# A change to a kernel

A Trainium2 kernel in raw Bass. Each change is traced through the code before it is run; then its result is given, and at the end why.

## The inputs

From the reference program:

~~~python
D_MODEL = 1024
BATCH = 1
SEQ = 256
DEPTH = 2
HEAD_DIM = 64
H_FOX = 4
H_DIFF = 4
H_STICK = 4
DIFF_V_DIM = 2 * HEAD_DIM
W_FOX = H_FOX * HEAD_DIM
W_DIFF_QK = 2 * H_DIFF * HEAD_DIM
W_DIFF = H_DIFF * DIFF_V_DIM
W_STICK = H_STICK * HEAD_DIM
N_BRANCH = 3
ROPE_THETA = 500000.0
ROPE_DIM = HEAD_DIM // 4
D_FF = 2816
CONV_WIDTH = 3
Q_BLOCK = 128
NORM_EPS = 1e-6
SPLITS = (W_FOX, W_FOX, W_FOX, W_DIFF_QK, W_DIFF_QK, W_DIFF, W_STICK, W_STICK, W_STICK, H_FOX, N_BRANCH * D_MODEL)
N_IN = 3 * W_FOX + 2 * W_DIFF_QK + W_DIFF + 3 * W_STICK + H_FOX + N_BRANCH * D_MODEL
kernel_name = "hybrid_fox_diff_stickbreaking_convffn"
_drawn_inputs = setup_inputs
def setup_inputs(seed: int = 0) -> dict:
    key = jax.random.key(seed)
    ks = jax.random.split(key, 20)
    f32 = jnp.float32
    nrm = lambda k, shp, s: jax.random.normal(k, shp, f32) * s
    return {
        'x': nrm(ks[0], (BATCH, SEQ, D_MODEL), 1.0),
        'attn_norm_g': 1.0 + nrm(ks[1], (DEPTH, D_MODEL), 0.02),
        'w_in': nrm(ks[2], (DEPTH, D_MODEL, N_IN), D_MODEL ** -0.5),
        'forget_bias': 2.0 + nrm(ks[3], (DEPTH, H_FOX), 0.5),
        'lam_q1': nrm(ks[4], (DEPTH, HEAD_DIM), 0.1),
        'lam_k1': nrm(ks[5], (DEPTH, HEAD_DIM), 0.1),
        'lam_q2': nrm(ks[6], (DEPTH, HEAD_DIM), 0.1),
        'lam_k2': nrm(ks[7], (DEPTH, HEAD_DIM), 0.1),
        'diff_subln_g': 1.0 + nrm(ks[8], (DEPTH, DIFF_V_DIM), 0.02),
        'w_br_fox': nrm(ks[9], (DEPTH, W_FOX, D_MODEL), W_FOX ** -0.5),
        'w_br_diff': nrm(ks[10], (DEPTH, W_DIFF, D_MODEL), W_DIFF ** -0.5),
        'w_br_stick': nrm(ks[11], (DEPTH, W_STICK, D_MODEL), W_STICK ** -0.5),
        'w_out': nrm(ks[12], (DEPTH, D_MODEL, D_MODEL), D_MODEL ** -0.5),
        'ffn_norm_g': 1.0 + nrm(ks[13], (DEPTH, D_MODEL), 0.02),
        'w_up': nrm(ks[14], (DEPTH, D_MODEL, 2 * D_FF), D_MODEL ** -0.5),
        'conv_w': nrm(ks[15], (DEPTH, CONV_WIDTH, 2 * D_FF), CONV_WIDTH ** -0.5),
        'conv_b': nrm(ks[16], (DEPTH, 2 * D_FF), 0.02),
        'w_down': nrm(ks[17], (DEPTH, D_FF, D_MODEL), D_FF ** -0.5),
        'final_norm_g': 1.0 + nrm(ks[18], (D_MODEL,), 0.02),
    }
def setup_inputs(seed=0):
    import zlib
    import numpy as np
    out = dict(_drawn_inputs(seed))
    spreads = {}
    factors = {'diff_subln_g': 5.201, 'ffn_norm_g': 2.912, 'conv_b': 2.925, 'final_norm_g': 2.908}
    for name, (base, spread) in spreads.items():
        noise = np.random.default_rng([zlib.crc32(name.encode()), seed]).standard_normal(out[name].shape)
        drawn = base * np.exp(spread * noise) if base else spread * noise
        out[name] = __import__('jax').numpy.asarray(drawn.astype(out[name].dtype))
    for name, factor in factors.items():
        out[name] = (out[name] * factor).astype(out[name].dtype)
    return out
~~~

## The kernel

This version passes the check below. Parts that the changes do not touch are left out, as marked.

~~~python
import math
import concourse.bass as bass
import numpy as np
from concourse import mybir
# ... lines 5 to 10 stand in the diff
P = 128
D = 1024
S = 256
DEPTH = 2
HD = 64
MT = S // P
KC = D // P
COLS = 512
PIECE = 2 * COLS
RING = 6
QKV = 3072
QKV_BLOCKS = QKV // COLS
GATE_BLOCKS = 3 * D // COLS
OUT_BLOCKS = D // COLS
D_FF = 2816
STEPS = D_FF // (2 * P)
PER_BLOCK = 4
P_GATES = PER_BLOCK * QKV_BLOCKS
P_BRANCH = P_GATES + PER_BLOCK * GATE_BLOCKS
P_OUT = P_BRANCH + PER_BLOCK * OUT_BLOCKS
P_FFN = P_OUT + PER_BLOCK * OUT_BLOCKS
PIECES = P_FFN + 6 * STEPS
# ... lines 33 to 38 stand in the diff
G_ATTN, G_FFN, WF, FBIAS, SUBLN, NOW = 0, 8, 16, 48, 52, 180
CONV = NOW
PARAMS = CONV + 16 * STEPS
LAMS = 4 * HD
O_STICK, O_DIFF, O_FOX = 0, 256, 768
LAM_INIT = [0.8 - 0.6 * math.exp(-0.3 * l) for l in range(DEPTH)]
QUARTERS = [(0, 0), (0, 1), (1, 0), (1, 1), (0, 2), (0, 3), (1, 2), (1, 3)]
TICKS = 8 * 3
# ... lines 47 to 53 stand in the diff
class Tally:
    def __init__(self, sem):
        self.sem, self.base, self.n = sem, 0, 0
    def link(self, eng, ins):
        ins.then_inc(self.sem, 1)
        self.n += 1
        eng.wait_ge(self.sem, self.base + self.n)
    def enter(self, i, per_turn):
        kept = (self.base, self.n)
        self.base, self.n = self.base + self.n + i * per_turn, 0
        return kept
    def leave(self, kept, turns, per_turn):
        assert self.n == per_turn, (self.n, per_turn)
        self.base, self.n = kept[0], kept[1] + turns * per_turn
def build(nc, x_in, stream, params, lam_rows, rope_in, g_final, out):
    def sb(name, shape, dt=F32):
        return nc.alloc_sbuf_tensor(name, shape, dt)
    def sem(name):
        return nc.alloc_semaphore(name)
# ... lines 73 to 76 left out
    a_hi = sb("a_hi", [P, KC, S], F32R)
    a_lo = sb("a_lo", [P, KC, S], F32R)
    b_hi = sb("b_hi", [P, KC, S], F32R)
    b_lo = sb("b_lo", [P, KC, S], F32R)
    qkv = sb("qkv", [P, MT, QKV])
    gates = sb("gates", [P, MT, 3 * D])
    rows = sb("rows", [P, MT, D])
# ... lines 84 to 87 left out
    wf_hi = sb("wf_hi", [P, 4 * KC], F32R)
    wf_lo = sb("wf_lo", [P, 4 * KC], F32R)
    rope = sb("rope", [P, 2, 64])
    staged = sb("staged", [P, 2, 2 * MT * P])
    turned = sb("turned", [P, 2, 4 * P])
# ... lines 93 to 109 stand in the diff
    later_bf = sb("later_bf", [P, P], BF16)
    later = sb("later", [P, P])
    tri_ones = sb("tri_ones", [P, 2 * P])
    ones_later = sb("ones_later", [P, 2 * P])
    neg_from = sb("neg_from", [P, 2 * P])
    zero_bf = sb("zero_bf", [P, COLS], BF16)
# ... lines 116 to 125 stand in the diff
        return ps[3 + 2 * (unit % 2) + c]
    raw_landed = [sem(f"raw_landed{i}") for i in range(RING)]
    landed_uses = [len(range(i, PIECES, RING)) for i in range(RING)]
# ... lines 129 to 135 stand in the diff
    lam_sums = sem("lam_sums")
    lam_exps = sem("lam_exps")
    ident_ready = sem("ident_ready")
# ... lines 139 to 145 stand in the diff
    r_row_ready = sem("r_row_ready")
    norm_hi = sem("norm_hi")
    norm_lo = sem("norm_lo")
    now_ready = sem("now_ready")
# ... lines 150 to 155 stand in the diff
    logf_ready = sem("logf_ready")
# ... lines 157 to 169 left out
    stick_exps = sem("stick_exps")
# ... lines 171 to 178 stand in the diff
    o_lo = sem("o_lo")
# ... lines 180 to 191 left out
    h_ready = sem("h_ready")
# ... lines 193 to 199 stand in the diff
    pool_step = Tally(sem("pool_step"))
# ... lines 201 to 206 left out
    block = nc.Block()
# ... lines 208 to 215 stand in the diff
                .then_inc(raw_landed[slot], 16)
        with sp.Fori(0, DEPTH) as l:
            for k in range(RING):
# ... lines 219 to 222 left out
            for k in range(PIECES % RING):
                n = PIECES - PIECES % RING + k
                load(l, n, k, l * PIECES + n + 1)
# ... lines 226 to 232 stand in the diff
    def _(pool):
        g = nc.gpsimd
        pool_step.link(pool, g.memset(ident[:], 0.0))
# ... lines 236 to 238 left out
        cut(ident[:], ALU.not_equal, 1.0, 1, -1).then_inc(ident_ready, 1)
# ... lines 240 to 246 stand in the diff
        cut(ident_bf[:], ALU.not_equal, 1.0, 1, -1)
        cut(mask_bf[:], ALU.is_ge, NEG, 1, -1)
# ... lines 249 to 253 left out
        def stage(u, unit, q_col):
            pool.wait_ge(unit_turned, unit + 1)
            dst = staged[:, u % 2, :].rearrange("p (a m n) -> p a m n", a=2, m=MT)
# ... lines 257 to 271 left out
        def keep_later(tile):
            d = diagonals(tile)
# ... lines 274 to 280 stand in the diff
            stage(SB, unit + SB, STICK + P * i).then_inc(unit_staged, 1)
# ... lines 282 to 285 left out
        def merge(l, j, m):
# ... lines 287 to 289 left out
            g.tensor_tensor(rows[:, m, j * COLS:(j + 1) * COLS], stick, fox, ALU.add).then_inc(mixed_ready, 1)
        def step_taps(l, s, par):
            pool.wait_ge(conv_done, 2 * (l * STEPS + s) + 2)
# ... lines 293 to 295 left out
        with pool.Fori(0, DEPTH) as l:
# ... lines 297 to 300 left out
            with pool.Fori(0, 2) as i:
                kept_turn = pool_step.enter(i, 4)
# ... lines 303 to 311 left out
                    step_taps(l, 2 * i + k + 1, (k + 1) % 2)
# ... lines 313 to 318 stand in the diff
        def round_piece(l, n, slot, r, free=None):
# ... lines 320 to 339 stand in the diff
                kc = 2 * i + k
# ... lines 341 to 352 stand in the diff
        def softmax_exp(l, i, u, c):
# ... lines 354 to 356 left out
            for q, (lo, hi) in enumerate(((0, P), (P, 3 * P))):
                col = 2 * c + q
                ins = a.activation(prob[:, u % 2, c, lo:hi], sc[:, lo:hi], ACT.Exp,
                                   bias=stats[:, u % 2, 0, col:col + 1],
                                   accum_out=stats[:, u % 2, 1, col:col + 1])
# ... lines 362 to 378 left out
        def round_pair(ready, value, bank, dst, i, done):
            act.wait_ge(ready, value)
            a.activation(pair(dst, i), ps[bank][:], ACT.Copy).then_inc(done, 1)
        def conv_begin(l, s, par, p):
            act.wait_ge(up_read, 4 + 2 * (STEPS * l + s) + p + 1)
            if p == 0:
                act.wait_ge(taps_ready, STEPS * l + s + 1)
            for g in range(2):
                c = 4 * (2 * p + g)
                ins = a.activation(conv[:, par, p, g, :], hidden[:, p, g, :], ACT.Identity,
                                   scale=taps[:, par, c + 2:c + 3], bias=taps[:, par, c + 3:c + 4])
            ins.then_inc(conv_begun, 1)
        def gate_tanh(l, s, par, p):
            act.wait_ge(conv_done, 4 + 2 * (STEPS * l + s) + p + 1)
            a.activation(squash[:, par, p, :], conv[:, par, p, 0, :], ACT.Tanh, scale=0.5).then_inc(tanh_done, 1)
        def round_h(l, s, par, p):
            act.wait_ge(h_ready, 2 * (STEPS * l + s) + p + 1)
            a.activation(a_hi[:, 2 * par + p, :], conv[:, par, p, 0, :], ACT.Copy).then_inc(h_hi, 1)
        def finish_step(l, s, par, j):
            if j == 0:
                gate_tanh(l, s, par, 1)
            if j == 1:
# ... lines 401 to 415 left out
                    gate_tanh(l, s, par, 0)
# ... lines 417 to 438 stand in the diff
                    B = 3 * i + b
# ... lines 440 to 447 stand in the diff
            act_step.link(act, a.activation(logf[:, 1, :], logf[:, 0, :], ACT.Abs))
# ... lines 449 to 455 stand in the diff
                        if tick == turn:
# ... lines 457 to 469 left out
                                    read_prob(k + c, u, c)
# ... lines 471 to 493 stand in the diff
                    a.activation(g, g, ACT.Tanh, scale=0.5).then_inc(gates_ready, 1)
# ... lines 495 to 499 left out
                for k in range(2, PER_BLOCK):
                    ahead(l, P_BRANCH + PER_BLOCK * j + k)
            ahead(l, P_OUT)
# ... lines 503 to 518 stand in the diff
            mlp_step(l, 0, 0, (P_FFN, 0, 0, 4))
# ... lines 520 to 522 left out
            for s in (STEPS - 2, STEPS - 1):
                mlp_step(l, s, s % 2, (P_FFN + 4 + 6 * (s - 1), 0, 0, 6))
# ... lines 525 to 533 stand in the diff
        def rest(l, n, slot):
            dve.wait_ge(hi_ready, l * PIECES + n + 1)
            v.tensor_tensor(w_lo[:, slot, :], raw[:, slot, :], w_hi[:, slot, :].bitcast(F32), ALU.subtract) \
                .then_inc(split_done, 1)
        def ahead(l, used, i=0, per=0):
# ... lines 539 to 558 stand in the diff
                kc = 2 * i + k
                ins = v.scalar_tensor_tensor(out=lo[:, kc, :], in0=ps[banks[i]][:, k * S:(k + 1) * S],
                                             scalar=now[:, gain + kc:gain + kc + 1],
                                             in1=hi[:, kc, :].bitcast(F32), op0=ALU.mult, op1=ALU.subtract)
            ins.then_inc(norm_lo, 1)
        def rest_pair(ready, value, bank, hi, lo, i, done):
            dve.wait_ge(ready, value)
            v.tensor_tensor(pair(lo, i), ps[bank][:], pair(hi, i).bitcast(F32), ALU.subtract).then_inc(done, 1)
# ... lines 567 to 581 left out
        def softmax_scale(l, i, u, c):
# ... lines 583 to 586 left out
            if u != FX and c == 1:
                dve_step.link(dve, v.tensor_scalar(r, r, lam[:, 7:8], None, ALU.mult))
                for q, (lo, hi) in enumerate(parts):
                    ins = v.scalar_tensor_tensor(out=prob[:, u % 2, 0, lo:hi], in0=prob[:, u % 2, 1, lo:hi],
# ... lines 591 to 598 left out
            else:
                dve_step.link(dve, ins)
        def subln_square(l, i):
# ... lines 602 to 619 stand in the diff
            dve.wait_ge(stick_logs, 4 * l + 2 * i + c + 1)
            v.scalar_tensor_tensor(out=prob_t[:, 0, c, :], in0=score_bank(0, c)[:, 0:384], scalar=0.0,
                                   in1=prob[:, 0, c, :], op0=ALU.max, op1=ALU.add).then_inc(stick_softplus, 1)
        def scale_hidden(l, s, par, p, piece):
            dve.wait_ge(piece_used, RING + PIECES * l + piece + 2 * p + 2)
            dve.wait_ge(r_row_ready, l + 1)
            v.tensor_tensor(hidden[:, p], ps[2 * par + p][:].rearrange("p (g t) -> p g t", g=2),
                            r_row[:].unsqueeze(1).broadcast_to([P, 2, S]), ALU.mult).then_inc(up_read, 1)
        def conv_finish(l, s, par, p):
            dve.wait_ge(conv_begun, 2 * (STEPS * l + s) + p + 1)
            for tap in (1, 0):
                back = 2 - tap
                for g in range(2):
                    c = 4 * (2 * p + g)
                    y = conv[:, par, p, g, back:S]
                    ins = v.scalar_tensor_tensor(out=y, in0=hidden[:, p, g, 0:S - back],
# ... lines 636 to 640 left out
        def gate_value(l, s, par, p):
            dve.wait_ge(tanh_done, 2 * (STEPS * l + s) + p + 1)
            t, gate, value = squash[:, par, p, :], conv[:, par, p, 0, :], conv[:, par, p, 1, :]
            dve_step.link(dve, v.scalar_tensor_tensor(out=t, in0=t, scalar=1.0, in1=gate, op0=ALU.add, op1=ALU.mult))
            v.tensor_tensor(gate, t, value, ALU.mult).then_inc(h_ready, 1)
        def rest_h(l, s, par, p):
            dve.wait_ge(h_hi, 2 * (STEPS * l + s) + p + 1)
            v.tensor_tensor(a_lo[:, 2 * par + p, :], conv[:, par, p, 0, :], a_hi[:, 2 * par + p, :].bitcast(F32),
                            ALU.subtract).then_inc(h_lo, 1)
        def finish_step(l, s, par, j):
            if j == 0:
                gate_value(l, s, par, 0)
# ... lines 653 to 669 left out
        def add_out(ready, value, bank, m, j, done):
            dve.wait_ge(ready, value)
            part = x[:, m, j * COLS:(j + 1) * COLS]
            v.scalar_tensor_tensor(out=part, in0=ps[bank][:], scalar=0.5, in1=part,
                                   op0=ALU.mult, op1=ALU.add).then_inc(done, 1)
# ... lines 675 to 694 stand in the diff
            v.tensor_tensor(wf_lo[:], now[:, WF:WF + 4 * KC], wf_hi[:].bitcast(F32), ALU.subtract) \
# ... lines 696 to 699 left out
            v.tensor_reduce(lam[:, 0:2], products, AX.X, ALU.add).then_inc(lam_sums, 1)
# ... lines 701 to 711 left out
            for m in range(MT):
                ins = v.scalar_tensor_tensor(out=logf[:, 0, 4 * m:4 * m + 4], in0=ps[OUT_BANK][:, 4 * m:4 * m + 4],
# ... lines 714 to 744 left out
            for j in range(OUT_BLOCKS):
                for m in range(MT):
# ... lines 747 to 749 left out
                    for b in range(3):
                        if m == 0:
                            dve.wait_ge(branch_ready, 6 * l + 3 * j + b + 1)
                        else:
                            dve.wait_ge(piece_used, RING + PIECES * l + P_BRANCH + PER_BLOCK * j + (1, 3, 4)[b])
                        v.scalar_tensor_tensor(out=gated[m][b], in0=gate_cols(m, j)[:, 2 - b, :], scalar=1.0,
# ... lines 756 to 766 stand in the diff
            ahead(l, P_OUT + 1)
            for i in (2, 3):
# ... lines 769 to 788 stand in the diff
                kept_turn = dve_step.enter(i, 8)
# ... lines 790 to 796 left out
            for k, (j, m) in enumerate(((0, 0), (0, 1), (1, 0), (1, 1))):
                if k < 3:
                    add_out(down_ready, 3 * l + k + 1, 4 + 2 * m + j, m, j, x_ready)
# ... lines 800 to 810 stand in the diff
        def product(out_ap, left, right, start, stop):
            (lh, ll), (rh, rl) = left, right
            t.matmul(out_ap, lh, rh, start=start, stop=False, skip_group_check=True)
            t.matmul(out_ap, lh, rl, start=False, stop=False, skip_group_check=True)
            return t.matmul(out_ap, ll, rh, start=False, stop=stop, skip_group_check=True)
        def left_of(act_pair, kc, m):
            return [z[:, kc, m * P:(m + 1) * P] for z in act_pair]
        def right_of(slot, k):
            return [z[:, slot, k * COLS:(k + 1) * COLS] for z in (w_hi, w_lo)]
        def quarter(l, n, slot, act_pair, bank, m, i):
            if m == 0:
                pe.wait_ge(split_done, RING + PIECES * l + n + 1)
            for k in range(2):
                ins = product(bank[:], left_of(act_pair, 2 * i + k, m), right_of(slot, k),
                              start=(i == 0 and k == 0), stop=(i == 3 and k == 1))
            if m == 1:
                ins.then_inc(piece_used, 1)
            elif i == 3:
                ins.then_inc(half_ready, 1)
        def turn_rows(src, i, bank, done):
            for k in range(2):
                for m in range(MT):
# ... lines 833 to 838 stand in the diff
                ins = t.transpose(ps[QK_BANK][:, b * P:(b + 1) * P], staged[:, u % 2, b * P:(b + 1) * P], ident[:])
# ... lines 840 to 843 left out
        def add(out_ap, left, right, start=False, stop=False):
            return t.matmul(out_ap, left, right, start=start, stop=stop, skip_group_check=True)
# ... lines 846 to 925 left out
        def up(l, s, par, slots, piece):
            for j in range(4):
                if j % 2 == 0:
                    pe.wait_ge(up_read, 2 * (STEPS * l + s) + j // 2 + 1)
                pe.wait_ge(split_done, RING + PIECES * l + piece + j + 1)
                chunk(l, s, par, j, range(KC), slots[j]).then_inc(piece_used, 1)
        def spread_factor(l):
            pe.wait_ge(r_ready, 2 * l + 2)
# ... lines 934 to 937 left out
        def first_up(l, n2, slots):
            for j in range(4):
                pe.wait_ge(split_done, RING + PIECES * l + P_FFN + j + 1)
                for i in range(2):
# ... lines 942 to 947 stand in the diff
                        pe.wait_ge(norm_lo, 4 * n2 + i + 1)
                    last = chunk(l, 0, 0, j, (2 * i, 2 * i + 1), slots[j])
                last.then_inc(piece_used, 1)
                if j == 1:
                    spread_factor(l)
        def down(l, s, par, slots, piece, final=False):
# ... lines 954 to 978 stand in the diff
                    for m, i in QUARTERS:
                        if i == 0:
# ... lines 981 to 993 stand in the diff
                for tick in range(TICKS):
                    for u, (first, score, third, value) in enumerate(UNIT_TICKS):
# ... lines 996 to 1003 left out
                    b = tick // 8
# ... lines 1005 to 1011 stand in the diff
            pe.wait_ge(diff_ready, 2 * l + 2)
            turn_rows(o_all, 1, O_BANKS[1], o_turned)
            turn_rows(o_all, 2, O_BANKS[2], o_turned)
            pe.wait_ge(out_read, UNITS * (l + 1))
            turn_rows(o_all, 3, O_BANKS[3], o_turned)
            for j in range(OUT_BLOCKS):
# ... lines 1018 to 1024 stand in the diff
            for half in range(2):
                for j in range(OUT_BLOCKS):
                    for m in range(MT):
# ... lines 1028 to 1035 left out
                        for i in (2 * half, 2 * half + 1):
                            if j == 0 and m == 0:
# ... lines 1038 to 1044 stand in the diff
                add(ps[4 + b][:], zero_bf[:, 0:P], zero_bf[:], start=True)
            with pe.Fori(0, 4) as turn:
# ... lines 1047 to 1082 left out
    conv = np.concatenate([conv_w, conv_b[None]], axis=0)
    conv = conv.reshape(4, 2, STEPS, 2, P).transpose(4, 2, 3, 1, 0).reshape(P, 16 * STEPS)
# ... lines 1085 to 1116 left out
~~~

## The check

Each version is built for the chip and then run in the instruction-level simulator with its race detector on. The run must end, and the outputs must be finite and agree with the reference within bounds. A version can fail by a data race, a semaphore race, a deadlock, NaN or inf, wrong values, a read of memory that it has not written, or a refusal by the build. The simulator fills memory that was never written with NaN and refuses most reads of bytes that still belong to an earlier tile. The race detector takes semaphore waits and drains, with what follows from them, as order. Queue order serves between TensorE's matmuls and transposes, except in the row-tile case below; on another engine it does not order a compute instruction's write after an earlier compute instruction's read, whatever the distance. It also counts as data races, when nothing orders them, two engines on one PSUM bank and 32-partition quadrant, reads included; two matmuls from different row tiles of one tiling mode into one bank and quadrant; and two Pool instructions in which different Q7 cores both read or both write the same 16 partitions, the cores being counted from each operand's start partition. A wait on an engine's compute instruction covers its earlier compute instructions. Most reads of SBUF or PSUM bytes last written under another tensor's name are refused, padding included.

## Change 1, to the kernel above

~~~diff
--- before.py
+++ after.py
@@ -5,6 +5,7 @@
 F32 = mybir.dt.float32
 F32R = mybir.dt.float32r
 BF16 = mybir.dt.bfloat16
+I32 = mybir.dt.int32
 ALU = mybir.AluOpType
 ACT = mybir.ActivationFunctionType
 AX = mybir.AxisListType
@@ -33,6 +34,7 @@
 HALVES = QKV_BLOCKS + GATE_BLOCKS + OUT_BLOCKS
 EPS = 1e-6
 NEG = -1e30
+READ_AT_START = 6
 UNITS = 8
 STICK, FOX, DIFF = 0, 256, 1536
 V_STICK, V_FOX, V_DIFF = 1024, 1280, 2560
@@ -47,7 +49,7 @@
 D0, D1, SB, FX = range(4)
 UNIT_TICKS = [(2, 4, 8, 10), (7, 9, 13, 15), (11, 13, 17, 20), (15, 17, 21, 23)]
 SUBLN_TICK = 18
-IN_TURN = 2 * 4 + 2 + 6
+IN_TURN = 2 * 4 + 2 + 3 + 10
 SOFT = {D0: 0, D1: 1, FX: 2}
 TURNS = {D0: 0, D1: 1, FX: 2}
 SPLIT_TICKS = [3, 5, 7, 9, 11, 13, 15, 17, 19, 21, 23, 24]
@@ -93,17 +95,16 @@
     prob = sb("prob", [P, 2, 2, 384])
     prob_t = rows[:, :, 0:768].rearrange("p u (c n) -> p u c n", c=2)
     square = rows[:, :, 768:D]
+    f_row = square[0:4, 1, :]
     decay = sb("decay", [P, 2, 3 * P])
     logf = sb("logf", [P, 3, 8])
     stats = sb("stats", [P, 2, 3, 4])
-    norm = sb("norm", [P, 5, 8])
-    rinv = sb("rinv", [P, 8])
+    norm = sb("norm", [P, 4, 4])
     r_tok = sb("r_tok", [P, 4])
     r_row = sb("r_row", [P, S])
     lam_in = sb("lam_in", [P, DEPTH, LAMS])
     lam_first = sb("lam_first", [P, DEPTH, 2])
     lam = sb("lam", [P, 8])
-    eps = sb("eps", [P, 2])
     ident = sb("ident", [P, P])
     ident_bf = sb("ident_bf", [P, P], BF16)
     mask_bf = sb("mask_bf", [P, P], BF16)
@@ -116,10 +117,12 @@
     conv = gates[:, 0, 0:2048].rearrange("p (s c g t) -> p s c g t", s=2, c=2, g=2)
     squash = gates[:, 1, 0:1024].rearrange("p (s c t) -> p s c t", s=2, c=2)
     g_fin = gates[:, 1, 2048:3072]
+    unused = (gates[:, 1, 1024:2048], gates[:, 0, 2048:3072])
     hidden = gates[:, 0, 2048:3072].rearrange("p (c g t) -> p c g t", c=2, g=2)
     gated = [[qkv[:, m, b * COLS:(b + 1) * COLS] for b in range(3)] for m in range(MT)]
     ps = [nc.alloc_psum_tensor(f"bank{b}", [P, COLS], F32) for b in range(8)]
     QK_BANK, OUT_BANK = 2, 7
+    QKV_BANKS = ((0, 1), (6, 7), (4, 5))
     ATTN_BANKS, FFN_BANKS = (2, 3, 4, 5), (6, 7, 4, 5)
     O_BANKS, MIXED_BANKS = (2, 3, 4, 7), (0, 1, 4, 5)
     def score_bank(unit, c):
@@ -129,7 +132,7 @@
     hi_ready = sem("hi_ready")
     split_done = sem("split_done")
     piece_used = sem("piece_used")
-    x_loaded = sem("x_loaded")
+    x_loaded = [sem(f"x_loaded{j}") for j in range(2)]
     params_loaded = sem("params_loaded")
     g_loaded = sem("g_loaded")
     consts_ready = sem("consts_ready")
@@ -139,7 +142,6 @@
     x_ready = sem("x_ready")
     mix_added = sem("mix_added")
     squares_ready = sem("squares_ready")
-    guess_ready = sem("guess_ready")
     x_turned = sem("x_turned")
     r_ready = sem("r_ready")
     r_spread = sem("r_spread")
@@ -150,6 +152,8 @@
     half_ready = sem("half_ready")
     block_read = sem("block_read")
     wf_ready = sem("wf_ready")
+    f_summed = sem("f_summed")
+    f_copied = sem("f_copied")
     f_ready = sem("f_ready")
     f_biased = sem("f_biased")
     f_logs = sem("f_logs")
@@ -171,8 +175,6 @@
     decay_ready = sem("decay_ready")
     unit_done = sem("unit_done")
     out_read = sem("out_read")
-    subln_squares = sem("subln_squares")
-    subln_guess = sem("subln_guess")
     diff_ready = sem("diff_ready")
     o_turned = sem("o_turned")
     o_hi = sem("o_hi")
@@ -193,7 +195,9 @@
     h_hi = sem("h_hi")
     h_lo = sem("h_lo")
     down_ready = sem("down_ready")
-    y_ready = sem("y_ready")
+    xg_ready = sem("xg_ready")
+    r_last = sem("r_last")
+    y_ready = [sem(f"y_ready{m}") for m in range(MT)]
     y_stored = sem("y_stored")
     act_step = Tally(sem("act_step"))
     dve_step = Tally(sem("dve_step"))
@@ -208,8 +212,10 @@
     block.__enter__()
     @block.sync
     def _(sp):
-        sp.dma_start(x[:, 0, :], x_in[0:P, :]).then_inc(x_loaded, 16)
-        sp.dma_start(x[:, 1, :], x_in[P:S, :]).then_inc(x_loaded, 16)
+        for j in range(2):
+            sp.dma_start(x[:, :, j * COLS:(j + 1) * COLS],
+                         x_in.rearrange("(m p) n -> p m n", p=P)[:, :, j * COLS:(j + 1) * COLS]) \
+                .then_inc(x_loaded[j], 16)
         def load(l, n, slot, free):
             sp.wait_ge(split_done, free)
             sp.dma_start(raw[:, slot, :], stream[bass.ds(l * PIECES + n, 1)].rearrange("a p n -> (a p) n")) \
@@ -226,7 +232,7 @@
         sp.wait_ge(mix_added, 4 * DEPTH)
         sp.dma_start(g_fin, g_final.partition_broadcast(P)).then_inc(g_loaded, 16)
         for m in range(MT):
-            sp.wait_ge(y_ready, m + 1)
+            sp.wait_ge(y_ready[m], 1)
             sp.dma_start(out[m * P:(m + 1) * P, :], rows[:, m, :]).then_inc(y_stored, 16)
         sp.wait_ge(y_stored, 16 * MT)
     @block.gpsimd
@@ -240,7 +246,7 @@
         for l in range(DEPTH):
             g.memset(lam_first[:, l, 0:1], -LAM_INIT[l])
             g.memset(lam_first[:, l, 1:2], 1.0 - LAM_INIT[l])
-        for tile, value in ((eps, EPS), (ident_bf, 0.0), (mask_bf, 0.0), (later_bf, 0.0), (later, 1.0),
+        for tile, value in ((ident_bf, 0.0), (mask_bf, 0.0), (later_bf, 0.0), (later, 1.0),
                             (tri_ones, 1.0), (ones_later, 1.0), (neg_from, -1.0), (zero_bf, 0.0)):
             last = g.memset(tile[:], value)
         pool_step.link(pool, last)
@@ -274,7 +280,7 @@
             return g.tensor_tensor(d, d, later[:].unsqueeze(1).broadcast_to([P, 2, P]), ALU.mult)
         def attention_turn(l, i):
             unit = UNITS * l + 4 * i
-            pool.wait_ge(block_read, 2 + 2 * ((QKV_BLOCKS + GATE_BLOCKS) * l + QKV_BLOCKS))
+            pool.wait_ge(block_read, READ_AT_START + 2 * ((QKV_BLOCKS + GATE_BLOCKS) * l + QKV_BLOCKS))
             for u in (D0, D1):
                 pool_step.link(pool, stage(u, unit + u, DIFF + 2 * P * i + P * u))
                 rotate(u).then_inc(unit_staged, 1)
@@ -313,6 +319,13 @@
             for s in (STEPS - 2, STEPS - 1):
                 step_taps(l, s, s % 2)
             pool_step.leave(kept, DEPTH, per_layer)
+        pool.wait_ge(g_loaded, 16)
+        for j in range(2):
+            cols = slice(j * COLS, (j + 1) * COLS)
+            pool.wait_ge(x_ready, 4 * DEPTH + 2 * j + 2)
+            for m in range(MT):
+                ins = g.tensor_tensor(rows[:, m, cols], x[:, m, cols], g_fin[:, cols], ALU.mult)
+        ins.then_inc(xg_ready, 1)
     @block.scalar
     def _(act):
         a = nc.scalar
@@ -320,20 +333,19 @@
             act.wait_ge(raw_landed[slot], 16 * (l * landed_uses[slot] + r + 1))
             act.wait_ge(piece_used, l * PIECES + n + 1 if free is None else free)
             a.activation(w_hi[:, slot, :], raw[:, slot, :], ACT.Copy).then_inc(hi_ready, 1)
+        def first_piece(l, k):
+            before = PIECES - PIECES % RING + k - (0 if k < PIECES % RING else RING)
+            round_piece(l, k, k, 0, free=RING + l * PIECES - (PIECES - before - 1))
         def ahead(l, used, i=0, per=0):
             n = used + RING
             if n < PIECES:
                 round_piece(l, n + i * per, n % RING, n // RING + i * (per // RING))
-        def norm_stats(n, ready, value):
+        def norm_stats(j, ready, value):
             act.wait_ge(ready, value)
             for m in range(MT):
-                last = a.activation(rows[:, m, :], x[:, m, :], ACT.Square, accum_out=norm[:, 0, m:m + 1])
+                last = a.activation(unused[j][:, m * COLS:(m + 1) * COLS], x[:, m, j * COLS:(j + 1) * COLS], ACT.Square,
+                                    accum_out=norm[:, 0, MT * j + m:MT * j + m + 1])
             last.then_inc(squares_ready, 1)
-        def norm_guess(n):
-            act.wait_ge(squares_ready, n + 1)
-            act_step.link(act, a.activation(norm[:, 2, 0:MT], norm[:, 0, 0:MT], ACT.Ln, bias=eps[:, 0:1],
-                                            scale=1.0 / D))
-            a.activation(norm[:, 3, 0:MT], norm[:, 2, 0:MT], ACT.Exp, scale=-0.5).then_inc(guess_ready, 1)
         def norm_round(n, i, banks, dst, gain):
             act.wait_ge(x_turned, 4 * n + i + 1)
             for k in range(2):
@@ -341,12 +353,12 @@
                 ins = a.activation(dst[:, kc, :], ps[banks[i]][:, k * S:(k + 1) * S], ACT.Copy,
                                    scale=now[:, gain + kc:gain + kc + 1])
             ins.then_inc(norm_hi, 1)
-        def read_block(l, b, m, piece, dst, factor):
+        def read_block(l, b, m, bank, piece, dst, factor):
             if m == 0:
                 act.wait_ge(half_ready, HALVES * l + b + 1)
             else:
                 act.wait_ge(piece_used, RING + PIECES * l + piece + PER_BLOCK)
-            a.activation(dst, ps[m][:], ACT.Copy, scale=r_tok[:, factor + m:factor + m + 1]).then_inc(block_read, 1)
+            a.activation(dst, ps[bank][:], ACT.Copy, scale=r_tok[:, factor + m:factor + m + 1]).then_inc(block_read, 1)
         def read_turned(unit, u):
             act.wait_ge(unit_turned, 2 + unit + 1)
             a.activation(turned[:, u % 2, :], ps[QK_BANK][:], ACT.Copy).then_inc(turned_ready, 1)
@@ -417,22 +429,25 @@
         act.dma_start(all_params[:], params).then_inc(params_loaded, 16)
         act.dma_start(rope[:], rope_in).then_inc(params_loaded, 16)
         act.dma_start(lam_in[:], lam_rows.partition_broadcast(P)).then_inc(params_loaded, 16)
-        act.sem_inc(block_read, 2)
+        act.sem_inc(block_read, READ_AT_START)
         with act.Fori(0, DEPTH) as l:
-            per_layer = 1 + 2 + 2 * 5 + 1
+            per_layer = 2 + 2 * 4
             kept = act_step.enter(l, per_layer)
             n1, n2 = 2 * l, 2 * l + 1
+            first_piece(l, 0)
+            first_piece(l, 1)
+            act.wait_ge(now_ready, l + 1)
+            norm_round(n1, 0, ATTN_BANKS, a_hi, G_ATTN)
+            norm_round(n1, 1, ATTN_BANKS, a_hi, G_ATTN)
+            norm_stats(0, x_ready, 4 * l + 2)
+            first_piece(l, 2)
+            norm_round(n1, 2, ATTN_BANKS, a_hi, G_ATTN)
+            norm_round(n1, 3, ATTN_BANKS, a_hi, G_ATTN)
+            first_piece(l, 3)
+            norm_stats(1, x_ready, 4 * l + 4)
+            first_piece(l, 4)
+            first_piece(l, 5)
             a.preload_act_table_set("natural_log_exp_and_others")
-            round_piece(l, 0, 0, 0, free=l * PIECES + RING)
-            act.wait_ge(now_ready, l + 1)
-            for k in range(4):
-                norm_round(n1, k, ATTN_BANKS, a_hi, G_ATTN)
-                if k < 3:
-                    round_piece(l, k + 1, k + 1, 0, free=l * PIECES + RING)
-            norm_stats(n1, x_ready, 4 * l + 4)
-            round_piece(l, 4, 4, 0, free=l * PIECES + RING)
-            norm_guess(n1)
-            round_piece(l, 5, 5, 0, free=l * PIECES + RING)
             act.wait_ge(r_ready, n1 + 1)
             with act.Fori(0, 2) as i:
                 for b in range(3):
@@ -440,8 +455,11 @@
                     for j in range(PER_BLOCK):
                         ahead(l, PER_BLOCK * b + j, i, 3 * PER_BLOCK)
                         if j >= 2:
-                            read_block(l, B, j - 2, PER_BLOCK * B, qkv[:, j - 2, bass.ds(B * COLS, COLS)],
+                            m = j - 2
+                            read_block(l, B, m, QKV_BANKS[b][m], PER_BLOCK * B, qkv[:, m, bass.ds(B * COLS, COLS)],
                                        2 if b == 0 else 0)
+            act.wait_ge(f_summed, l + 1)
+            a.activation(f_row[:], ps[OUT_BANK][0:4, 0:S], ACT.Copy).then_inc(f_copied, 1)
             act.wait_ge(lam_sums, l + 1)
             a.activation(lam[:, 2:4], lam[:, 0:2], ACT.Exp).then_inc(lam_exps, 1)
             act.wait_ge(f_biased, l + 1)
@@ -449,7 +467,7 @@
             act_step.link(act, a.activation(logf[:, 1, :], logf[:, 1, :], ACT.Exp, scale=-1.0))
             a.activation(logf[:, 1, :], logf[:, 1, :], ACT.Ln, bias=1.0).then_inc(f_logs, 1)
             with act.Fori(0, 2) as i:
-                kept_turn = act_step.enter(i, 5)
+                kept_turn = act_step.enter(i, 4)
                 unit = UNITS * l + 4 * i
                 for tick in range(TICKS + 1):
                     for u, (turn, score, third, values) in enumerate(UNIT_TICKS):
@@ -471,23 +489,17 @@
                         if tick == values:
                             col = (O_DIFF + 2 * P * i, O_DIFF + 2 * P * i + P, O_STICK + P * i, O_FOX + P * i)[u]
                             read_out(unit + u, col)
-                    if tick == SUBLN_TICK:
-                        act.wait_ge(subln_squares, 2 * l + i + 1)
-                        act_step.link(act, a.activation(norm[:, 2, 0:4], norm[:, 0, 0:4], ACT.Ln,
-                                                        bias=eps[:, 0:1], scale=1.0 / (2 * HD)))
-                        a.activation(norm[:, 3, 0:4], norm[:, 2, 0:4], ACT.Exp, scale=-0.5) \
-                            .then_inc(subln_guess, 1)
                     if tick % 8 in (6, 0) and tick:
                         b, m = (tick - 1) // 8, int(tick % 8 == 0)
                         B = QKV_BLOCKS + 3 * i + b
-                        read_block(l, B, m, PER_BLOCK * B, gates[:, m, bass.ds((3 * i + b) * COLS, COLS)], 0)
+                        read_block(l, B, m, m, PER_BLOCK * B, gates[:, m, bass.ds((3 * i + b) * COLS, COLS)], 0)
                     for j in range(3 * PER_BLOCK):
                         if SPLIT_TICKS[j] == tick:
                             ahead(l, P_GATES + j, i, 3 * PER_BLOCK)
-                act_step.leave(kept_turn, 2, 5)
-            a.preload_act_table_set("exp_and_others")
+                act_step.leave(kept_turn, 2, 4)
             for i in range(4):
                 round_pair(o_turned, 4 * l + i + 1, O_BANKS[i], b_hi, i, o_hi)
+            a.preload_act_table_set("exp_and_others")
             for j in range(OUT_BLOCKS):
                 for m in range(MT):
                     g = gate_cols(m, j)
@@ -503,16 +515,15 @@
             ahead(l, P_OUT + 1)
             for i in (2, 3):
                 round_pair(mixed_turned, 4 * l + i + 1, 2 + i, a_hi, i, mixed_hi)
-            for k in range(2, 7):
+            for k in range(2, 6):
                 ahead(l, P_OUT + k)
-                if k >= 5:
-                    norm_round(n2, k - 5, FFN_BANKS, b_hi, G_FFN)
+            norm_stats(0, mix_added, 4 * l + 2)
+            norm_round(n2, 0, FFN_BANKS, b_hi, G_FFN)
+            norm_round(n2, 1, FFN_BANKS, b_hi, G_FFN)
+            ahead(l, P_OUT + 6)
             norm_round(n2, 2, FFN_BANKS, b_hi, G_FFN)
             norm_round(n2, 3, FFN_BANKS, b_hi, G_FFN)
-            norm_stats(n2, mix_added, 4 * l + 4)
-            a.preload_act_table_set("natural_log_exp_and_others")
-            norm_guess(n2)
-            a.preload_act_table_set("exp_and_others")
+            norm_stats(1, mix_added, 4 * l + 4)
             ahead(l, P_OUT + 7)
             act.wait_ge(r_spread, l + 1)
             a.activation(r_row[:], ps[6][:, 0:S], ACT.Copy).then_inc(r_row_ready, 1)
@@ -525,9 +536,11 @@
             for j in range(3):
                 finish_step(l, STEPS - 1, (STEPS - 1) % 2, j)
             act_step.leave(kept, DEPTH, per_layer)
-        a.preload_act_table_set("natural_log_exp_and_others")
-        norm_stats(2 * DEPTH, x_ready, 4 * DEPTH + 4)
-        norm_guess(2 * DEPTH)
+        norm_stats(0, x_ready, 4 * DEPTH + 2)
+        norm_stats(1, x_ready, 4 * DEPTH + 4)
+        act.wait_ge(r_last, 1)
+        act.wait_ge(xg_ready, 1)
+        a.activation(rows[:, 0, :], rows[:, 0, :], ACT.Copy, scale=norm[:, 2, 0:1]).then_inc(y_ready[0], 1)
     @block.vector
     def _(dve):
         v = nc.vector
@@ -539,20 +552,27 @@
             n = used + RING
             if n < PIECES:
                 rest(l, n + i * per, n % RING)
-        def newton(cols):
-            guess, mean, t = norm[:, 3, 0:cols], norm[:, 1, 0:cols], norm[:, 4, 0:cols]
-            dve_step.link(dve, v.tensor_tensor(t, guess, guess, ALU.mult))
-            dve_step.link(dve, v.tensor_tensor(t, t, mean, ALU.mult))
-            dve_step.link(dve, v.tensor_scalar(t, t, -0.5, 1.5, ALU.mult, ALU.add))
-            dve_step.link(dve, v.tensor_tensor(rinv[:, 0:cols], guess, t, ALU.mult))
+        def inverse_root(cols):
+            mean, y, t = norm[:, 1, 0:cols], norm[:, 2, 0:cols], norm[:, 3, 0:cols]
+            dve_step.link(dve, v.tensor_scalar(y.bitcast(I32), mean.bitcast(I32), -0.5, float(0x5F3759DF),
+                                               ALU.mult, ALU.add))
+            for _ in range(3):
+                dve_step.link(dve, v.tensor_tensor(t, y, mean, ALU.mult))
+                dve_step.link(dve, v.scalar_tensor_tensor(out=t, in0=t, scalar=-0.5, in1=y, op0=ALU.mult, op1=ALU.mult))
+                last = v.scalar_tensor_tensor(out=y, in0=t, scalar=1.5, in1=y, op0=ALU.add, op1=ALU.mult)
+                if _ < 2:
+                    dve_step.link(dve, last)
+            return last
         def norm_factor(n):
-            dve.wait_ge(squares_ready, n + 1)
-            dve_step.link(dve, v.tensor_scalar(norm[:, 1, 0:MT], norm[:, 0, 0:MT], 1.0 / D, EPS, ALU.mult, ALU.add))
-            dve.wait_ge(guess_ready, n + 1)
-            newton(MT)
-        def keep_factor():
-            v.tensor_copy(r_tok[:, 0:MT], rinv[:, 0:MT])
-            v.tensor_scalar(r_tok[:, MT:2 * MT], rinv[:, 0:MT], HD ** -0.5, None, ALU.mult).then_inc(r_ready, 1)
+            dve.wait_ge(squares_ready, 2 * n + 2)
+            mean = norm[:, 1, 0:MT]
+            dve_step.link(dve, v.tensor_tensor(mean, norm[:, 0, 0:MT], norm[:, 0, MT:2 * MT], ALU.add))
+            dve_step.link(dve, v.tensor_scalar(mean, mean, 1.0 / D, EPS, ALU.mult, ALU.add))
+            return inverse_root(MT)
+        def keep_factor(n):
+            dve_step.link(dve, norm_factor(n))
+            v.tensor_copy(r_tok[:, 0:MT], norm[:, 2, 0:MT])
+            v.tensor_scalar(r_tok[:, MT:2 * MT], norm[:, 2, 0:MT], HD ** -0.5, None, ALU.mult).then_inc(r_ready, 1)
         def norm_rest(n, i, banks, hi, lo, gain):
             dve.wait_ge(norm_hi, 4 * n + i + 1)
             for k in range(2):
@@ -602,18 +622,15 @@
             dve.wait_ge(out_read, UNITS * l + 4 * i + D1 + 1)
             both = o_all[:, :, bass.ds(O_DIFF + 2 * P * i, 2 * P)]
             dve_step.link(dve, v.tensor_tensor(square, both, both, ALU.mult))
-            v.tensor_reduce(norm[:, 0, 0:4].rearrange("p (m h) -> p m h", m=MT),
-                            square.rearrange("p m (h n) -> p m h n", h=2), AX.X, ALU.add).then_inc(subln_squares, 1)
+            dve_step.link(dve, v.tensor_reduce(norm[:, 0, :].rearrange("p (m h) -> p m h", m=MT),
+                                               square.rearrange("p m (h n) -> p m h n", h=2), AX.X, ALU.add))
         def subln_scale(l, i):
-            dve.wait_ge(subln_squares, 2 * l + i + 1)
-            dve_step.link(dve, v.tensor_scalar(norm[:, 1, 0:4], norm[:, 0, 0:4], 1.0 / (2 * HD), EPS,
-                                               ALU.mult, ALU.add))
-            dve.wait_ge(subln_guess, 2 * l + i + 1)
-            newton(4)
+            dve_step.link(dve, v.tensor_scalar(norm[:, 1, :], norm[:, 0, :], 1.0 / (2 * HD), EPS, ALU.mult, ALU.add))
+            dve_step.link(dve, inverse_root(4))
             for m in range(MT):
                 for h in range(2):
                     o = o_all[:, m, bass.ds(O_DIFF + 2 * P * i + P * h, P)]
-                    ins = v.scalar_tensor_tensor(out=o, in0=o, scalar=rinv[:, 2 * m + h:2 * m + h + 1],
+                    ins = v.scalar_tensor_tensor(out=o, in0=o, scalar=norm[:, 2, 2 * m + h:2 * m + h + 1],
                                                  in1=now[:, SUBLN:SUBLN + P], op0=ALU.mult, op1=ALU.mult)
             ins.then_inc(diff_ready, 1)
         def softplus(l, i, c):
@@ -675,20 +692,23 @@
         dve.sem_inc(split_done, RING)
         dve.sem_inc(conv_done, 4)
         dve.sem_inc(up_read, 4)
-        dve.wait_ge(x_loaded, 16 * MT)
-        dve.sem_inc(x_ready, 4)
+        for j in range(2):
+            dve.wait_ge(x_loaded[j], 16)
+            dve.sem_inc(x_ready, 2)
         with dve.Fori(0, DEPTH) as l:
             n1, n2 = 2 * l, 2 * l + 1
-            per_layer = 5 + 4 + 2 * IN_TURN + 5 + 2 * 2 * STEPS
+            per_layer = 12 + 4 + 2 * IN_TURN + 12 + 2 * 2 * STEPS
             kept = dve_step.enter(l, per_layer)
             dve.wait_ge(now_ready, l + 1)
+            norm_rest(n1, 0, ATTN_BANKS, a_hi, a_lo, G_ATTN)
             rest(l, 0, 0)
-            for i in range(4):
-                norm_rest(n1, i, ATTN_BANKS, a_hi, a_lo, G_ATTN)
-                if i < 3:
-                    rest(l, i + 1, i + 1)
-            norm_factor(n1)
-            keep_factor()
+            norm_rest(n1, 1, ATTN_BANKS, a_hi, a_lo, G_ATTN)
+            rest(l, 1, 1)
+            norm_rest(n1, 2, ATTN_BANKS, a_hi, a_lo, G_ATTN)
+            rest(l, 2, 2)
+            norm_rest(n1, 3, ATTN_BANKS, a_hi, a_lo, G_ATTN)
+            rest(l, 3, 3)
+            keep_factor(n1)
             rest(l, 4, 4)
             rest(l, 5, 5)
             dve_step.link(dve, v.tensor_copy(wf_hi[:], now[:, WF:WF + 4 * KC]))
@@ -756,11 +776,11 @@
                                                in1=ps[2 + 3 * m + b][:], op0=ALU.add, op1=ALU.mult) \
                             .then_inc(branch_read, 1)
                     if m == 0:
-                        ahead(l, P_BRANCH + PER_BLOCK * j)
-                        ahead(l, P_BRANCH + PER_BLOCK * j + 1)
                         if j == 1:
                             for i in range(2):
                                 rest_pair(mixed_hi, 4 * l + i + 1, i, a_hi, a_lo, i, mixed_lo)
+                        ahead(l, P_BRANCH + PER_BLOCK * j)
+                        ahead(l, P_BRANCH + PER_BLOCK * j + 1)
                 for k in range(2, PER_BLOCK):
                     ahead(l, P_BRANCH + PER_BLOCK * j + k)
             ahead(l, P_OUT)
@@ -769,20 +789,20 @@
                 rest_pair(mixed_hi, 4 * l + i + 1, 2 + i, a_hi, a_lo, i, mixed_lo)
             out_half = HALVES * l + QKV_BLOCKS + GATE_BLOCKS
             out_used = RING + PIECES * l + P_OUT
-            for k in (2, 3, 4):
-                ahead(l, P_OUT + k)
+            ahead(l, P_OUT + 2)
+            ahead(l, P_OUT + 3)
             add_out(half_ready, out_half + 1, 0, 0, 0, mix_added)
             add_out(piece_used, out_used + 6, 1, 1, 0, mix_added)
+            ahead(l, P_OUT + 4)
             ahead(l, P_OUT + 5)
+            add_out(half_ready, out_half + 2, 2, 0, 1, mix_added)
             norm_rest(n2, 0, FFN_BANKS, b_hi, b_lo, G_FFN)
-            ahead(l, P_OUT + 6)
-            add_out(half_ready, out_half + 2, 2, 0, 1, mix_added)
+            add_out(piece_used, out_used + 8, 3, 1, 1, mix_added)
             norm_rest(n2, 1, FFN_BANKS, b_hi, b_lo, G_FFN)
-            add_out(piece_used, out_used + 8, 3, 1, 1, mix_added)
             norm_rest(n2, 2, FFN_BANKS, b_hi, b_lo, G_FFN)
             norm_rest(n2, 3, FFN_BANKS, b_hi, b_lo, G_FFN)
-            norm_factor(n2)
-            keep_factor()
+            ahead(l, P_OUT + 6)
+            keep_factor(n2)
             ahead(l, P_OUT + 7)
             mlp_step(l, 0, 0, (P_FFN, 0, 0, 4))
             with dve.Fori(0, 4) as i:
@@ -800,11 +820,10 @@
                 else:
                     add_out(piece_used, RING + PIECES * (l + 1), 4 + 2 * m + j, m, j, x_ready)
             dve_step.leave(kept, DEPTH, per_layer)
-        norm_factor(2 * DEPTH)
-        dve.wait_ge(g_loaded, 16)
-        for m in range(MT):
-            v.scalar_tensor_tensor(out=rows[:, m, :], in0=x[:, m, :], scalar=rinv[:, m:m + 1], in1=g_fin,
-                                   op0=ALU.mult, op1=ALU.mult).then_inc(y_ready, 1)
+        norm_factor(2 * DEPTH).then_inc(r_last, 1)
+        dve.wait_ge(r_last, 1)
+        dve.wait_ge(xg_ready, 1)
+        v.tensor_scalar(rows[:, 1, :], rows[:, 1, :], norm[:, 2, 1:2], None, ALU.mult).then_inc(y_ready[1], 1)
     @block.tensor
     def _(pe):
         t = nc.tensor
@@ -833,6 +852,10 @@
                     ins = t.transpose(ps[bank][:, k * S + m * P:k * S + (m + 1) * P],
                                       src[:, m, (2 * i + k) * P:(2 * i + k + 1) * P], ident[:])
             ins.then_inc(done, 1)
+        def turn_x(ready, value, pairs, banks):
+            pe.wait_ge(ready, value)
+            for i in pairs:
+                turn_rows(x, i, banks[i], x_turned)
         def turn_unit(unit, u):
             pe.wait_ge(unit_staged, unit + 1)
             for b in range(4):
@@ -942,6 +965,8 @@
                     if j == 0:
                         pe.wait_ge(norm_lo, 4 * n2 + i + 1)
                     chunk(l, 0, 0, j, (2 * i, 2 * i + 1), slots[j])
+                if j == 0:
+                    turn_x(mix_added, 4 * l + 4, (2, 3), FFN_BANKS)
             for j in range(4):
                 for i in (2, 3):
                     if j == 0:
@@ -954,25 +979,26 @@
             for p in range(2):
                 pe.wait_ge(h_lo, 2 * (STEPS * l + s) + p + 1)
                 pe.wait_ge(split_done, RING + PIECES * l + piece + p + 1)
+                ending = final and p == 1
                 for k, (j, m) in enumerate(((0, 0), (0, 1), (1, 0), (1, 1))):
+                    if ending and k == 3:
+                        turn_x(x_ready, 4 * (l + 1) + 2, (0, 1), ATTN_BANKS)
                     ins = product(ps[4 + 2 * m + j][:], left_of((a_hi, a_lo), 2 * par + p, m),
-                                  right_of(slots[p], j), start=False, stop=final and p == 1)
-                    if final and p == 1 and k < 3:
+                                  right_of(slots[p], j), start=False, stop=ending)
+                    if ending and k < 3:
                         ins.then_inc(down_ready, 1)
                 ins.then_inc(piece_used, 1)
+            if final:
+                turn_x(x_ready, 4 * (l + 1) + 4, (2, 3), ATTN_BANKS)
         def slots_from(n, count):
             return [(n + k) % RING for k in range(count)]
-        def turn_x(ready, value, pairs, banks):
-            pe.wait_ge(ready, value)
-            for i in pairs:
-                turn_rows(x, i, banks[i], x_turned)
         pe.sem_inc(piece_used, RING)
         pe.sem_inc(unit_turned, 2)
         pe.wait_ge(ident_ready, 1)
+        turn_x(x_ready, 2, (0, 1), ATTN_BANKS)
+        turn_x(x_ready, 4, (2, 3), ATTN_BANKS)
         with pe.Fori(0, DEPTH) as l:
             n1, n2 = 2 * l, 2 * l + 1
-            turn_x(x_ready, 4 * l + 2, (0, 1), ATTN_BANKS)
-            turn_x(x_ready, 4 * l + 4, (2, 3), ATTN_BANKS)
             with pe.Fori(0, 2) as turn:
                 for b in range(3):
                     B = 3 * turn + b
@@ -981,13 +1007,18 @@
                             pe.wait_ge(block_read, 2 * ((QKV_BLOCKS + GATE_BLOCKS) * l + B) + m + 1)
                         if m == 0 and b == 0:
                             pe.wait_ge(norm_lo, 4 * n1 + i + 1)
-                        quarter(l, PER_BLOCK * B + i, (PER_BLOCK * b + i) % RING, (a_hi, a_lo), ps[m], m, i)
+                        quarter(l, PER_BLOCK * B + i, (PER_BLOCK * b + i) % RING, (a_hi, a_lo), ps[QKV_BANKS[b][m]],
+                                m, i)
             pe.wait_ge(wf_ready, l + 1)
+            pe.wait_ge(block_read, 2 * ((QKV_BLOCKS + GATE_BLOCKS) * l + QKV_BLOCKS) + 2)
+            for kc in range(KC):
+                ins = product(ps[OUT_BANK][0:4, 0:S], [z[:, 4 * kc:4 * kc + 4] for z in (wf_hi, wf_lo)],
+                              [z[:, kc, :] for z in (a_hi, a_lo)], start=(kc == 0), stop=(kc == KC - 1))
+            ins.then_inc(f_summed, 1)
+            pe.wait_ge(f_copied, l + 1)
             for m in range(MT):
-                for kc in range(KC):
-                    ins = product(ps[OUT_BANK][:, 4 * m:4 * m + 4], left_of((a_hi, a_lo), kc, m),
-                                  [z[:, 4 * kc:4 * kc + 4] for z in (wf_hi, wf_lo)],
-                                  start=(kc == 0), stop=(kc == KC - 1))
+                ins = add(ps[OUT_BANK][:, 4 * m:4 * m + 4], f_row[:, m * P:(m + 1) * P], ident[0:4, 0:4],
+                          start=True, stop=True)
             ins.then_inc(f_ready, 1)
             pe.wait_ge(consts_ready, 1)
             with pe.Fori(0, 2) as turn:
@@ -1005,7 +1036,7 @@
                     m, i = QUARTERS[tick % 8]
                     B = 3 * turn + b
                     if i == 0:
-                        pe.wait_ge(block_read, 2 * ((QKV_BLOCKS + GATE_BLOCKS) * l + QKV_BLOCKS + B) + m + 1)
+                        pe.wait_ge(block_read, 4 + 2 * ((QKV_BLOCKS + GATE_BLOCKS) * l + QKV_BLOCKS + B) + m + 1)
                     quarter(l, P_GATES + PER_BLOCK * B + i, (PER_BLOCK * b + i) % RING, (a_hi, a_lo), ps[m], m, i)
             pe.wait_ge(out_read, UNITS * l + 4 + SB + 1)
             turn_rows(o_all, 0, O_BANKS[0], o_turned)
@@ -1018,7 +1049,7 @@
                 for k, (m, i) in enumerate(QUARTERS):
                     if j == 1 and k == 4:
                         pe.wait_ge(mixed_ready, 4 * l + 2)
-                        pe.wait_ge(block_read, 2 + 2 * (QKV_BLOCKS + GATE_BLOCKS) * (l + 1))
+                        pe.wait_ge(block_read, READ_AT_START + 2 * (QKV_BLOCKS + GATE_BLOCKS) * (l + 1))
                         for pair_ in (0, 1):
                             turn_rows(rows, pair_, MIXED_BANKS[pair_], mixed_turned)
                     branch(l, j, m, i)
@@ -1038,7 +1069,6 @@
                                 pe.wait_ge(mixed_lo, 4 * l + i + 1)
                             n = P_OUT + 4 * half + 2 * j + i % 2
                             quarter(l, n, n % RING, (a_hi, a_lo), ps[2 * j + m], m, i)
-            turn_x(mix_added, 4 * l + 4, (2, 3), FFN_BANKS)
             first_up(l, n2, slots_from(P_FFN, 4))
             pe.wait_ge(r_row_ready, l + 1)
             for b in range(4):
~~~

### Trace

1. Hunks in order.
   - Constants: `I32`, `READ_AT_START = 6`, `IN_TURN` 16 to 23.
   - Buffers: `f_row` inside `square`, `norm` [P,4,4], `rinv` and `eps` gone, `unused` over `gates`, `QKV_BANKS = ((0, 1), (6, 7), (4, 5))`.
   - Semaphores: `x_loaded` and `y_ready` become lists; `f_summed`, `f_copied`, `xg_ready`, `r_last` are new; the guess and subln ones go.
   - SP: x is loaded by column halves.
   - Pool: no eps memset, new `block_read` value, the final x*g product.
   - ACT: `first_piece`, halved `norm_stats`, bank argument of `read_block`, copy of `f_row`, table preloads moved, scaling of row block 0.
   - DVE: `inverse_root`, new per-layer counts, reordered rests, scaling of row block 1.
   - PE: `turn_x` moved into `first_up` and `down`, banks for QKV, transposed forget product, new `block_read` waits.

2. Tally counts. `inverse_root` links 1 + 3*3 - 1 = 9 and returns the last instruction. `keep_factor` gives 2 + 9 + 1 = 12, matching the two 12s in `per_layer`. Subln: square 2, scale 1 + 9 + 1 = 11, together 13 = 3 + 10, so `IN_TURN` = 23 agrees. ACT loses one link per turn (5 to 4) and one per guess (1 + 2 + 10 + 1 to 2 + 8). These close.

3. Inverse root values. The int32 mean is converted to fp32, times -0.5 plus 0x5F3759DF, and written as int32. The Trainium skill says integers are exact only below 2^24, so the seed loses low bits, which three Newton steps absorb. Each step is y*(1.5 - 0.5*mean*y*y). Correct.

4. `norm_stats` targets. `unused[1]` is the `hidden` region. Could a scratch write hit live data? At layer start it waits `x_ready` 4l+4, which DVE gives after its last conv work. In the FFN part `scale_hidden` waits `r_row_ready`, an ACT increment after both stats. `g_fin` is gates[:,1,2048:3072], disjoint from both scratch halves. `squares_ready` rises 2 per norm, and `2 * n + 2` matches. Closed.

5. `first_piece`. PIECES = 64 + 66 = 130, 130 % 6 = 4. For k=0, before = 126 and free = 6 + 130l - 3: piece 126 used. For k=3, before = 129, free = 6 + 130l. For k=4, before = 124, free = 6 + 130l - 5. Each waits for the slot's last user. Slots close.

6. But the old first wait, `free=l * PIECES + RING`, also stood before `norm_round(n1, 0, ...)`. Does anything replace it for `a_hi`? In the final `down`, s = 10, par = 0, p = 1: PE issues `turn_x(x_ready, 4 * (l + 1) + 2, (0, 1), ...)`, then the k=3 product reading `a_hi[:, 1, 128:256]`. ACT for the next layer waits `piece_used` for pieces 126 and 127, `now_ready`, and the first pair's `x_turned`, then writes `a_hi` kc 0 and 1. Piece 129 holds the k=3 product, and neither piece wait reaches it; `x_turned` precedes it. Only Pool's wait before `now_ready` could close this, and those lines are left out. This stays possible.

7. Deadlock in `down`: `turn_x` before k=3 needs two x adds, fed by `down_ready` 3l+1 and 3l+2, already issued. The later `turn_x` needs 4(l+1)+4, fed by the final `piece_used`, issued before it. No cycle. Banks 4 and 5 have been read by the adds then.

8. QKV bank turns. `block_read` starts at 6. Write r for the reads done in layer l, so the semaphore is 6 + 24l + r. The PE wait for block B, half m is 24l + 2B + m + 1, thus r >= 2(B-3) + m + 1. B=0: trivially met. B=3, m=0: r >= 1, the read of B=0 m=0 in bank 0. B=5, m=1: r >= 6, the read of B=2 m=1 in bank 5. Correct for a three-deep rotation.

9. Forget product. PE now waits `block_read, 2 * ((QKV_BLOCKS + GATE_BLOCKS) * l + QKV_BLOCKS) + 2` = 24l + 14, so r >= 8. It then writes `ps[OUT_BANK][0:4, 0:S]`, and OUT_BANK = 7. Who last used bank 7? `QKV_BANKS[1]` = (6, 7), so B=1 and B=4 with m=1. B=4 m=1 is read 2*4 + 2 = 10. The wait covers reads through B=3 m=1, bank 1, and leaves reads 9 and 10 uncovered.

10. Does another wait cover read 10? B=5's `quarter` waits `split_done` of pieces 20 to 23. ACT rounds piece 23 in `ahead` with used = 17, that is B=4, j=1. ACT's `read_block` for B=4 runs at j=2 (bank 6) and j=3 (bank 7), both after that rounding. So piece 23 gives no order. `wf_ready` follows DVE's early wf split and depends on no QKV read. B=5's own reads wait need only r >= 6. The loop and the code down to the product are printed; no further wait there covers read 10.

11. So on ACT `a.activation(dst, ps[7][:], ...)` over 128 partitions and on PE the matmul into ps[7] partitions 0 to 3 have no order. PE queue order does order its own writes of bank 7, but not ACT's read. The Trainium skill's PSUM page says two engines on one bank and 32-partition quadrant at once collide, and a TensorE write against a ScalarE read is such a pair. This occurs in each layer, from layer 0.

12. Remaining uses. The gate waits with +4 give r >= 11 + 2B + m, covering the QKV reads of banks 0 and 1 and the previous gate block. `f_row` is written by ACT from PSUM and multiplied with `ident[0:4, 0:4]`; `f_copied` precedes the transposing matmul, which overwrites bank 7 afterwards. K = 4, M = 128, N = 4, partitions start at 0: legal.

13. Tail. Pool writes `rows` from SBUF x and g_fin, waiting `g_loaded` and `x_ready`. ACT and DVE wait `xg_ready` and `r_last`, and each raises its own `y_ready[m]`. Closed.

14. Weighing: no deadlock, count error or wrong formula turned up. The bank 7 wait is two reads short, which the printed lines settle on every run; the `a_hi` overlap hangs on an unseen wait and comes later. The forecast is a data race, with PE's forget product against ACT's read of QKV block 4, half 1, met first in layer 0.

Verdict before the run: it fails with a data race (chance of passing: 7 in 100).

### Result

The version failed with a data race.

~~~text
PsumBankConflict: PSUM bank conflict (core 0): PE WRITE(bank7) and the earlier Activation READ(bank7) both use PSUM bank 7, partitions 0-31, and nothing orders them: the earlier instruction is Activation instruction #51 and engine PE is only synchronized with Activation instructions through #47.
Prior Instruction I-808 : ACT Activation out=[dt.float32@qkv_set:R[Activation_tmp_806][[6144, 128], [1, 512]]] in=[dt.float32@bank7_set:[[512, 128], [1, 512]], 0, dt.float32@r_tok_set+1:[[4, 128], [1, 1]], 0] func=ActivationFunctionType.Copy  update:S[block_read]++1
Current Instruction I-3517 :  PE Matmult wait:S[block_read]>=R[PE_tmp_3514] out=[dt.float32@bank7_set:[[512, 4], [1, 256]]] in=[dt.float32r@a_hi_set:[[2048, 128], [1, 256]], dt.float32r@wf_hi_set:[[32, 128], [1, 4]]] start_tensor_calc=True stop_tensor_calc=False tile_size=(128, 32) tile_position=(0, 0) 
~~~

## Trying a fix

Steps 9 to 11 found this fault. Activation #51 is the read of bank 7 that they left uncovered, and PE is synchronized through #47 only. The tenth read needs 24l + 16. Step 6 leaves a similar short wait open for `a_hi`; it is mended too.

~~~diff
--- before.py
+++ after.py
@@ -437,4 +437,5 @@
             first_piece(l, 0)
             first_piece(l, 1)
+            act.wait_ge(piece_used, RING + l * PIECES)
             act.wait_ge(now_ready, l + 1)
             norm_round(n1, 0, ATTN_BANKS, a_hi, G_ATTN)
@@ -1011,5 +1012,5 @@
                                 m, i)
             pe.wait_ge(wf_ready, l + 1)
-            pe.wait_ge(block_read, 2 * ((QKV_BLOCKS + GATE_BLOCKS) * l + QKV_BLOCKS) + 2)
+            pe.wait_ge(block_read, 2 * ((QKV_BLOCKS + GATE_BLOCKS) * l + QKV_BLOCKS) + 4)
             for kc in range(KC):
                 ins = product(ps[OUT_BANK][0:4, 0:S], [z[:, 4 * kc:4 * kc + 4] for z in (wf_hi, wf_lo)],
~~~

The first wait now needs ten reads, so bank 7 is free. ACT reaches read 10 on pieces PE has already used, so no cycle arises. The second wait puts the last product, which reads `a_hi` chunk 1, before ACT overwrites it; that product needs only DVE's adds and earlier splits, and in layer 0 the starting increment satisfies the wait. No tally changes. The remaining risk is a fault in left-out lines that the first one hid. Chance of passing: 84 in 100.

The patched version passed the check.

The run confirms that the two waits together pass; it was not run on a chip. The 24l + 16 wait cures the reported fault with no more order than needed. The `a_hi` wait guards against an overlap that left-out Pool lines may already exclude, and no run tested it alone. Where those lines exclude it, the wait adds nothing needed; where they do not, it ends the last product's overlap with `norm_round(n1, 0, ...)`. "needs only DVE's adds and earlier splits" omits `h_lo`, already waited for at p = 1.

## Why change 1 failed

The message and the PSUM page give the rule: two engines on one bank and quadrant need an order. Before the change QKV used banks 0 and 1, so bank 7 held no QKV sum. A ScalarE read that overlaps a TensorE write collides and mostly returns wrong data, so a chip is exposed whenever the timing overlaps. The product could also overwrite values of block 4 not yet copied.

The trace in hindsight. The forecast was right. Steps 9 and 10 decided it, and both hold. The runs leave step 6 open: the first stopped before layer 1, and the patched version already carries the added `piece_used` wait. With that wait, ACT's write of `a_hi` chunks 0 and 1 follows the k = 3 product whatever the left-out Pool lines do. Without it, the order would rest on those lines.

To carry over. When an accumulator rotation gains banks, see that every later user of one of those banks is ordered after the last read of that bank, a user that had no such wait before included. Where a counting semaphore gives the order, the wait is for its starting value, plus the reads of earlier layers, plus the index of that last read in the layer.
